# A change to a kernel

A Trainium2 kernel in raw Bass. Each change is traced through the code before it is run; then its result is given, and at the end why.

## The inputs

From the reference program:

~~~python
D_MODEL = 1024
BATCH = 1
SEQ = 1024
DEPTH = 1
HEAD_DIM = 64
MIX_WIDTH = D_MODEL
NSA_HEADS = (MIX_WIDTH // 2) // HEAD_DIM
NSA_KV_GROUPS = 2
NSA_GROUP_SIZE = NSA_HEADS // NSA_KV_GROUPS
NSA_WIDTH = NSA_HEADS * HEAD_DIM
NSA_KV_WIDTH = NSA_KV_GROUPS * HEAD_DIM
CMP_BLOCK = 32
CMP_STRIDE = 16
CMP_HIDDEN = 256
SEL_BLOCK = 64
SEL_TOPK = 16
SEL_FORCE = 1e4
WINDOW = 512
Q_BLOCK = 128
RWKV_HEADS = (MIX_WIDTH - NSA_WIDTH) // HEAD_DIM
RWKV_WIDTH = RWKV_HEADS * HEAD_DIM
DECAY_LORA = 64
AAA_LORA = 64
GATE_LORA = 128
RWKV_GN_EPS = 64e-5
D_FF = 2816
MEM_TOKENS = 256
MEM_HEADS = 4
MEM_HEAD_DIM = D_MODEL // MEM_HEADS
ROPE_THETA = 10000.0
NORM_EPS = 1e-6
NEG_INF = -1e30
NSA_SPLITS = (NSA_WIDTH,) + (NSA_KV_WIDTH,) * 6 + (3 * NSA_HEADS,)
RWKV_SPLITS = (RWKV_WIDTH,) * 3 + (DECAY_LORA, AAA_LORA, GATE_LORA)
NSA_COLS = sum(NSA_SPLITS)
RWKV_COLS = sum(RWKV_SPLITS)
IN_COLS = NSA_COLS + RWKV_COLS
kernel_name = 'hybrid_nsa_rwkv7_macaron_block'
~~~

The reference program's inputs, by name, type and shape:

~~~text
x: float32 [1, 1024, 1024]
mem: float32 [1, 256, 1024]
ffn1_pre_g: float32 [1, 1024]
ffn1_w_gate: float32 [1, 1024, 2816]
ffn1_w_up: float32 [1, 1024, 2816]
ffn1_w_down: float32 [1, 2816, 1024]
ffn1_post_g: float32 [1, 1024]
mix_pre_g: float32 [1, 1024]
w_in: float32 [1, 1024, 3096]
cmp_pe_k: float32 [1, 32, 64]
cmp_w1_k: float32 [1, 2048, 256]
cmp_w2_k: float32 [1, 256, 64]
cmp_pe_v: float32 [1, 32, 64]
cmp_w1_v: float32 [1, 2048, 256]
cmp_w2_v: float32 [1, 256, 64]
nsa_out_g: float32 [1, 512]
rwkv_mu: float32 [1, 1792]
rwkv_w0: float32 [1, 512]
rwkv_w2: float32 [1, 64, 512]
rwkv_a0: float32 [1, 512]
rwkv_a2: float32 [1, 64, 512]
rwkv_g2: float32 [1, 128, 512]
rwkv_k_k: float32 [1, 512]
rwkv_k_a: float32 [1, 512]
rwkv_r_k: float32 [1, 512]
rwkv_gn_g: float32 [1, 512]
rwkv_gn_b: float32 [1, 512]
w_out: float32 [1, 1024, 1024]
mix_post_g: float32 [1, 1024]
mem_pre_g: float32 [1, 1024]
mem_kv_g: float32 [1, 1024]
mem_wq: float32 [1, 1024, 1024]
mem_wk: float32 [1, 1024, 1024]
mem_wv: float32 [1, 1024, 1024]
mem_wo: float32 [1, 1024, 1024]
mem_post_g: float32 [1, 1024]
ffn2_pre_g: float32 [1, 1024]
ffn2_w_gate: float32 [1, 1024, 2816]
ffn2_w_up: float32 [1, 1024, 2816]
ffn2_w_down: float32 [1, 2816, 1024]
ffn2_post_g: float32 [1, 1024]
~~~

## The kernel

This version passes the check below. Parts that the changes do not touch are left out, as marked.

~~~python
from contextlib import ExitStack, contextmanager, nullcontext
import numpy as np
import concourse.bass as bass
from concourse import mybir
P = 128
F32 = mybir.dt.float32
F32R = mybir.dt.float32r
ALU = mybir.AluOpType
ACT = mybir.ActivationFunctionType
AX_X = mybir.AxisListType.X
D = 1024
T = 1024
KD = D // P
# ... lines 14 to 59 left out
    masks, at = {}, SBUF_TOP
# ... lines 61 to 65 left out
    tiles, at = {}, PLACE["fr_lg"]
# ... lines 67 to 91 left out
def down_plan(after):
    engine, takes, needs, lag = {}, {}, {}, {}
    def event(e, eng, us, *after_, late=HOP):
        engine[e], takes[e], needs[e], lag[e] = eng, us, [x for x in after_ if x], late
# ... lines 96 to 131 left out
    for q in range(6):
        for u, fs in enumerate(UNITS_OF):
# ... lines 134 to 136 left out
            prev = order[-1] if order else None
# ... lines 138 to 203 left out
def ffn_products(core, tag, w_gate, w_up, w_down, kept_dram, hi, lo, y, consts, x_in, x_out, post_gain, spare, lo_name, work_name, half_done=None, first_gain=None,
# ... lines 205 to 210 left out
    before, after = first_gain is not None, next_gain is not None
# ... lines 212 to 216 left out
    with core.stage() as ctx:
# ... lines 218 to 236 left out
        def quarter(t, k, h):
            return t[:, 4 * k:4 * k + 4, h * HALF:(h + 1) * HALF]
# ... lines 239 to 254 left out
        split_lo = core.sem(f"{tag}_split_lo")
# ... lines 256 to 341 left out
        def mm_through(q, chunk, half=1):
# ... lines 343 to 402 left out
        def _(sp):
# ... lines 404 to 413 left out
            def home(i, name):
                e, n = STORED[name]
                return kept_dram[bass.ds(i * 8 * P + (2 * e + n) * P, P), :]
# ... lines 417 to 1029 left out
        def _(pe):
# ... lines 1031 to 1137 left out
            def turn(n, src, t):
# ... lines 1139 to 1199 left out
def shape_tables():
    half, NB = 32, 63
# ... lines 1202 to 1225 left out
CH = 64
NCH = T // CH
PAIRS = 4
RW = PAIRS * P
DH = 64
NB = 63
CMP_COL = 5 * P
LEVELS = 5
# ... lines 1234 to 1253 left out
ISSUE = 0.61
# ... lines 1255 to 1263 left out
    for e, before in needs.items():
# ... lines 1265 to 1283 left out
        at, eng = min((max(free[g], min(r.values())), g) for g, r in ready.items() if r)
# ... lines 1285 to 1298 left out
def joint_plan():
    engine, takes, needs = {}, {}, {}
    def event(e, eng, us, *after):
        engine[e], takes[e], needs[e] = eng, us, [x for x in after if x]
# ... lines 1303 to 1325 left out
    for c in range(NCH):
        for n, name in enumerate(PRODUCTS):
            def out_of(x, chunk=c):
# ... lines 1329 to 1341 stand in the diff
                event(("inverse", c), "dve", 1.7, out_of(name))
    event(("root_o",), "act", 1.8, ("exp", 4 * UNITS - 1), ("tile_inv", 1))
# ... lines 1344 to 1346 left out
    for step in range(3):
        event(("mix_y", step), "dve", 1.3, ("mix_y", step - 1) if step else ("root_y", 0))
# ... lines 1349 to 1380 left out
def across_of(hi):
    part = hi[:, 7, :].bitcast(F32).rearrange("p (j x) -> p j x", j=2)
    return [part[:, j, 0:4 * CH].rearrange("p (q w c) -> p q w c", q=2, w=2) for j in range(2)]
def load_queries(sp, g, hi, rot_hi, rot_lo, q_in):
    for w, rot in enumerate((rot_hi, rot_lo)):
        src = rot[g % 2 * 4 * DH:(g % 2 + 1) * 4 * DH, g // 2 * P:(g // 2 + 1) * P].rearrange("(h d) t -> d h t", d=DH)
        for half in range(2):
            sp.dma_start(queries_of(hi)[half * CH:(half + 1) * CH, g % 3, w].bitcast(F32), src).then_inc(q_in[g % 3], 16)
# ... lines 1389 to 1392 left out
def attend_and_recur(core, tag, rot_hi, rot_lo, kc_hi_dram, kc_lo_dram, v_tok, vc_dram, gates,
# ... lines 1394 to 1400 left out
    with core.stage() as ctx:
# ... lines 1402 to 1405 left out
        m_gram, m_lev = (masks[n][:].rearrange("p (w c) -> p w c", c=CH) for n in ("m_gram", "m_lev"))
# ... lines 1407 to 1427 left out
        GB, GK, L, AX = two("GB", 4, CH), two("GK", 2, CH), two("L", CH), two("AX", 2, CH)
        LTm = [sbuf(nc, ctx, f"{tag}_LTm{j}", [P, LEVELS, PAIRS, CH]) for j in range(2)]
# ... lines 1430 to 1449 left out
        copied = core.sems(f"{tag}_copied", 2)
# ... lines 1451 to 1457 left out
        by_dve = core.sems(f"{tag}_by_dve", 2)
# ... lines 1459 to 1462 left out
        mix_rooted, mix_step = core.sem(f"{tag}_mix_rooted"), core.sem(f"{tag}_mix_step")
# ... lines 1464 to 1468 left out
        dn = numbered(["gram_b", "gram_l", "gram_k", *[f"t{lv}" for lv in range(LEVELS - 1)], "tf", "gr_r", "gr"])
        an = numbered(["turn_bk", "ax", *[f"yt{lv}" for lv in range(LEVELS)], "wu", "out", "square", "var"])
        gn = numbered(["one", "start", *[f"lev{lv}" for lv in range(LEVELS)]])
        def through(numbers, c, name):
            return c // 2 * len(numbers) + numbers[name]
        def over_pairs(tile):
            return tile.unsqueeze(1).broadcast_to([P, PAIRS, CH])
        def result(j, at, width=CH):
# ... lines 1477 to 1495 left out
        def _(sp):
# ... lines 1497 to 1502 left out
            for e in plan:
# ... lines 1504 to 1506 left out
                if e[0] == "rw" and e[1] + 2 < NCH and e[2] in ("ax", "s", "out"):
                    c, j, name = e[1], e[1] % 2, e[2]
                    if name == "ax":
                        sp.wait_ge(products[j], through(pn, c, name))
# ... lines 1511 to 1513 left out
                    elif name == "s":
                        sp.wait_ge(products[j], through(pn, c, name))
                        load_op(sp, c + 2, 3, ops, ops_dram, ops_in)
                    else:
                        sp.wait_ge(products[j], through(pn, c, name))
                        load_v(sp, c + 2, V, rv_dram, V_in)
            lead(sp)
        @block.gpsimd
        def _(pool):
# ... lines 1523 to 1526 left out
            pool.wait_ge(levels_in, 32)
# ... lines 1528 to 1534 stand in the diff
                    if u % PAIRS > 1:
                        pool.wait_ge(folded, u // PAIRS * (PAIRS - 1) + u % PAIRS - 1)
                    nc.gpsimd.tensor_tensor(o_sq[:, 0, :], o_sq[:, 0, :], o_sq[:, u % PAIRS, :], ALU.add).then_inc(folded, 1)
                if e[0] == "masked":
                    c, j = e[1], e[1] % 2
                    pool.wait_ge(by_dve[j], through(dn, c, "gram_l"))
                    op(j, T0[j][:], L[j][:], over_pairs(m_one[:]), ALU.mult)
# ... lines 1542 to 1549 stand in the diff
        @block.tensor
        def _(pe):
# ... lines 1552 to 1579 left out
            def turn_probs(n):
                u, f = FILLS[n]
                pe.wait_ge(scaled, steps_through(last_step(u, f)))
                if n:
                    pe.wait_ge(copied[(n - 1) % 2], (n - 1) // 2 + 1)
# ... lines 1585 to 1589 left out
            def values(n):
                u, f = FILLS[n]
                blocks, g = turns(u)[f], u % PAIRS // 2
                pe.wait_ge(copied[n % 2], n // 2 + 1)
# ... lines 1594 to 1611 left out
            def recur(c, name):
                j = c % 2
                def dve(what, chunk=c):
                    pe.wait_ge(by_dve[j], through(dn, chunk, what))
# ... lines 1616 to 1656 left out
                elif name[:2] == "yt":
                    lv = int(name[2:])
# ... lines 1659 to 1726 left out
        def _(act):
# ... lines 1728 to 1777 left out
            for e in plan:
# ... lines 1779 to 1795 left out
                elif e[0] == "root_y":
                    part = y_var[:, :, e[1] * QW:(e[1] + 1) * QW]
# ... lines 1798 to 1800 left out
        def _(dve):
# ... lines 1802 to 1835 left out
                def op(out, in0, in1, how):
                    nc.vector.tensor_tensor(out, in0, in1, how).then_inc(by_dve[j], 1)
# ... lines 1838 to 1862 left out
            for e in plan:
# ... lines 1864 to 1887 left out
                elif e[0] == "mix_y":
                    part, step = yT[:, :, 0:QW], e[1]
# ... lines 1890 to 1903 left out
MIXED, PROJECTED, CHUNKS = 14, 25, 41
# ... lines 1905 to 1925 left out
KINDS, COLS = front_chunks()
def front_plan():
    engine, takes, needs, lag = {}, {}, {}, {}
    at = {kind: c for c, kind in enumerate(KINDS)}
    def event(e, eng, us, *after, late=HOP):
        engine[e], takes[e], needs[e], lag[e] = eng, us, [x for x in after if x], late
# ... lines 1932 to 2014 left out
    for t in range(2):
# ... lines 2016 to 2019 left out
        event(("mlo", t), "dve", 1.4, ("mhi", t), t and ("mlo", 0))
    event(("load_w1", 0), "sp", ISSUE, ("load", 3), late=7.0)
    event(("load_w1", 1), "sp", ISSUE, ("hid", 0), late=14.0)
    for s in range(2):
        event(("spread", s), "sp", 4 * ISSUE, ("evac", MIXED + s), ("gather", 0) if s else ("store_ops", 2), s == 0 and ("res", 2), late=4.5)
        event(("gather", s), "dve", 2.6, ("spread", s), *([("hid", 0)] if s else [("zw", 3), ("rate", 3, 1), ("g", 3, 1)]))
        event(("hid", s), "pe", 8.0, ("gather", s), ("load_w1", s), ("bonus", 3, s), s and ("hid", 0))
        event(("silu", s), "act", 2.0, ("hid", s), s and ("silu", 0))
# ... lines 2028 to 2037 stand in the diff
    return in_order(engine, takes, needs, lag)
def project_and_prepare(core, tag, a, hi, lo, consts, gates, end_decay, rot_hi, rot_lo, v_tok, rv_tok, kc_hi_out, kc_lo_out, vc_out,
                        ops_dram, gate_dram, bonus_dram, mem, km, vm, y, raw_in, kv_stored, split_w, dense_ps, lead, load_masks, first_in):
    nc = core.nc
    ident = consts["ident"]
    plan = front_plan()
# ... lines 2044 to 2050 stand in the diff
        w_hi, w_lo = split_w
        six = sbuf(nc, ctx, f"{tag}_six", [P, 6, T])
# ... lines 2053 to 2059 left out
        w2 = sbuf(nc, ctx, f"{tag}_w2", [P, RW])
        w2_full = sbuf(nc, ctx, f"{tag}_w2_full", [P, RW])
        g2 = sbuf(nc, ctx, f"{tag}_g2", [P, RW])
# ... lines 2063 to 2080 left out
        xs, r_hi, r_lo = six[:, 0:2, :], six[:, 2:4, :], six[:, 4:6, :]
        cos, sin = dec[:, 0, :], dec[:, 1, :]
        w0 = xr[:, 2, 0:RW]
        tri, pairsum = xr[:, 2, RW + P:RW + 3 * P], xr[:, 2, RW + 3 * P:T]
# ... lines 2085 to 2092 left out
        def s(name):
            return core.sem(f"{tag}_{name}")
# ... lines 2095 to 2101 stand in the diff
        w2_zeroed, raised = s("w2_zeroed"), s("raised")
        rate_mm, rate_done, squared, norm_mm, rooted = (s(n) for n in ("rate_mm", "rate_done", "squared", "norm_mm", "rooted"))
# ... lines 2104 to 2107 left out
        rotated, hi_rotated, lo_rotated = s("rotated"), s("hi_rotated"), s("lo_rotated")
# ... lines 2109 to 2111 left out
        slab_in = core.sems(f"{tag}_slab_in", CHUNKS - PROJECTED)
# ... lines 2113 to 2138 left out
        def home(c):
            kind, p = KINDS[c]
            if kind == "lora":
                return lora
            if kind == "gate":
                return glo
            if kind in "krv":
                return krv[:, p % 2, "krv".index(kind), :]
            if kind == "memk":
                return km_sb[p]
            if kind == "memv":
                return vT_sb[:, p, :]
            return xr[:, (c - MIXED) % 3, :]
        @block.sync
        def _(sp):
# ... lines 2154 to 2171 left out
            def load(c):
# ... lines 2173 to 2186 left out
                weights = {"memk": wk_dram, "memv": wv_dram}.get(KINDS[c][0], w_dram)
                if c >= 2:
                    sp.dma_start(raw_of(c), weights[:, :, COLS[c]:COLS[c] + P]).then_inc(raw_in[c % 2] if m < 0 else slab_in[m], 16)
                if c == PROJECTED - 2:
                    for n in range(3):
                        sp.wait_ge(op_stored[n], 16 * PAIRS)
                    for b in range(2):
                        sp.wait_ge(r_stored[b], 32)
# ... lines 2195 to 2213 stand in the diff
            def load_compression():
                for s, name in enumerate("kv"):
                    with nc.allow_non_contiguous_dma("position table per feature"):
                        for par in range(2):
                            src = a[f"cmp_pe_{name}"].rearrange("(j two) d -> two d j", two=2)
                            sp.dma_start(c_pos[par * DH:(par + 1) * DH, s, :], src[par]).then_inc(c_small, 16)
                    sp.dma_start(c_w2[:, s], a[f"cmp_w2_{name}"].rearrange("(m p) d -> p m d", p=P)).then_inc(c_small, 16)
                with nc.allow_non_contiguous_dma("swapped halves"):
                    for q in range(2):
                        sp.dma_start(c_w2s[:, :, q * 32:q * 32 + 32],
                                     a["cmp_w2_k"].rearrange("(m p) d -> p m d", p=P)[:, :, (1 - q) * 32:(1 - q) * 32 + 32]
                                     ).then_inc(c_small, 16)
                sp.dma_start(c_tab[:, 0], a["ccos"]).then_inc(c_small, 16)
                sp.dma_start(c_tab[:, 1], a["csin"]).then_inc(c_small, 16)
            for e in plan:
                if e[0] == "load":
                    load(e[1])
                    load_first(e[1])
                    if e[1] == 0:
                        with nc.allow_non_contiguous_dma("blend per feature"):
                            sp.dma_start(mu[:, 0, :], a["rwkv_mu"].rearrange("(c p) -> p c", p=P)).then_inc(mu_in, 16)
                    elif e[1] == 3:
                        load_small()
# ... lines 2237 to 2242 stand in the diff
                    sp.dma_start(c_w1[:], a["cmp_w1_" + "kv"[e[1]]].rearrange("(j p) m -> p j m", p=P)).then_inc(w1_in, 16)
                elif e[0] == "store_ops":
# ... lines 2245 to 2256 left out
                elif e[0] == "store_v":
# ... lines 2258 to 2260 left out
                    else:
                        sp.wait_ge(wide_read, use_of(("turn", n)) + 1)
# ... lines 2263 to 2283 left out
                elif e[0] == "load_mem":
# ... lines 2285 to 2289 left out
                    sp.dma_start(g_mem, a["mem_kv_g"].rearrange("(o n) -> o n", o=1).broadcast_to([P, D])).then_inc(mem_in, 16)
# ... lines 2291 to 2293 left out
                elif e[0] == "tables":
                    sp.wait_ge(res_done, 16)
                    sp.wait_ge(decay_done, PAIRS)
                    sp.dma_start(cos, a["cos_t"]).then_inc(tables_in, 16)
                    sp.dma_start(sin, a["sin_t"]).then_inc(tables_in, 16)
                elif e[0] == "swap":
# ... lines 2300 to 2302 left out
                    if n >= 2:
                        sp.wait_ge(rotated, 3 * (n - 1))
# ... lines 2305 to 2327 left out
        def _(pool):
            nc.gpsimd.memset(w2_full[64:P, :], 0.0).then_inc(w2_zeroed, 1)
        @block.tensor
        def _(pe):
# ... lines 2332 to 2363 left out
            for e in plan:
# ... lines 2365 to 2387 left out
                        mm.then_inc(mem_turned, 1)
# ... lines 2389 to 2395 stand in the diff
                    for t in range(TT):
                        mm = nc.tensor.matmul(wide_ps[:, of_tile(t)], lora[:, of_tile(t)], w2_full[:, chan], start=True, stop=True)
                    mm.then_inc(wide_mm, 1)
                elif e[0] == "cum":
                    wide_free(e)
                    for t in range(4):
                        mm = nc.tensor.matmul(wide_ps[:, t * 2 * P:(t + 1) * 2 * P], sg[:, of_tile(4 * e[2] + t)], tri, start=True, stop=True)
                    mm.then_inc(wide_mm, 1)
                elif e[0] == "turn":
# ... lines 2405 to 2412 left out
                    for t in range(TT):
                        mm = nc.tensor.transpose(wide_ps[:, of_tile(t)], home(c)[:, of_tile(t)], ident[:])
# ... lines 2415 to 2421 stand in the diff
                    nc.tensor.matmul(half_ps[h][:], w2[64:P, of_tile(p)], lora[64:P, of_half(h)], start=True, stop=True).then_inc(rate_mm, 1)
                elif e[0] == "norm":
# ... lines 2424 to 2426 left out
                    nc.tensor.matmul(half_ps[h][:], pairsum, sq[:, of_half(h)], start=True, stop=True).then_inc(norm_mm, 1)
                elif e[0] == "g":
# ... lines 2429 to 2431 left out
                    nc.tensor.matmul(half_ps[h][:], g2[:, of_tile(p)], glo[:, of_half(h)], start=True, stop=True).then_inc(g_mm, 1)
# ... lines 2433 to 2438 left out
                elif e[0] == "hid":
                    s = e[1]
                    pe.wait_ge(gathered, 4 * s + 4)
                    pe.wait_ge(w1_in, 16 * s + 16)
# ... lines 2443 to 2448 left out
                elif e[0] == "cout":
                    pe.wait_ge(c_small, 160)
# ... lines 2451 to 2462 left out
        def _(act):
# ... lines 2464 to 2489 left out
            for e in plan:
# ... lines 2491 to 2498 left out
                elif e[0] == "evac":
# ... lines 2500 to 2508 left out
                    elif KINDS[c][0] == "mixers":
                        nc.scalar.activation(home(c), dense_ps[:, c % 2, :], ACT.Sigmoid).then_inc(evacuated, 1)
                    else:
                        nc.scalar.copy(home(c), dense_ps[:, c % 2, :]).then_inc(evacuated, 1)
# ... lines 2513 to 2564 left out
                elif e[0] == "tcopy":
                    n = e[1]
                    act.wait_ge(wide_mm, use_of(("turn", n)) + 1)
# ... lines 2568 to 2574 left out
                elif e[0] == "rsig":
                    p, h = e[1], e[2]
# ... lines 2577 to 2588 stand in the diff
                    act.wait_ge(norm_mm, 2 * p + h + 1)
                    nc.scalar.activation(sq[:, of_half(h)], half_ps[h][:], ACT.Sqrt).then_inc(rooted, 1)
# ... lines 2591 to 2605 left out
                elif e[0] == "rhi":
                    n = e[1]
                    act.wait_ge(rotated, 3 * n + 3)
# ... lines 2609 to 2614 left out
                    nc.scalar.copy(r_hi[:, n % 2, :].bitcast(F32R), home(at[("rot", n)])).then_inc(hi_rotated, 1)
        @block.vector
        def _(dve):
# ... lines 2618 to 2623 stand in the diff
                                        pairsum.unsqueeze(1).broadcast_to([P, PAIRS, P]), ALU.mult).then_inc(vec_step, 1)
                dve.wait_ge(vec_step, 3)
# ... lines 2626 to 2632 stand in the diff
                elif e[0] == "w_lo":
                    c = e[1]
# ... lines 2635 to 2638 left out
                elif e[0] == "mix":
# ... lines 2640 to 2642 left out
                    nc.vector.scalar_tensor_tensor(out=home(c)[:, 1:T], in0=dense_ps[:, c % 2, 0:T - 1], scalar=mu[:, 0, z_chunk:z_chunk + 1],
                                                   in1=home(c)[:, 1:T], op0=ALU.mult, op1=ALU.add).then_inc(mixed, 1)
# ... lines 2645 to 2701 left out
                elif e[0] == "vmean":
                    n = e[1]
                    dve.wait_ge(wide_read, use_of(("turn", n)) + 1)
# ... lines 2705 to 2713 left out
                elif e[0] == "bonus":
# ... lines 2715 to 2717 left out
                    dve.wait_ge(wide_mm, use_of(("turn", p)) + 1)
# ... lines 2719 to 2726 left out
                elif e[0] == "gather":
                    s = e[1]
                    dve.wait_ge(c_small, 160)
# ... lines 2730 to 2742 left out
                elif e[0] == "cfin":
                    dve.wait_ge(out_mm, e[1] + 1)
                    if e[1] == 0:
# ... lines 2746 to 2749 left out
                        nc.vector.tensor_copy(kc_parts[:, 0, :].bitcast(F32R), kc[:, 0, :]).then_inc(kc_step, 1)
                        dve.wait_ge(kc_step, 3)
# ... lines 2752 to 2764 stand in the diff
                    n = e[1]
                    dve.wait_ge(hi_rotated, n + 1)
# ... lines 2767 to 2772 left out
                    nc.vector.tensor_tensor(r_lo[:, n % 2, :].bitcast(F32R), home(at[("rot", n)]), r_hi[:, n % 2, :], ALU.subtract).then_inc(lo_rotated, 1)
# ... lines 2774 to 2780 left out
    late = same & (n[:, None] % CH <= n[None, :] % CH)
# ... lines 2782 to 2795 left out
QUARTERS = 4
QW = T // QUARTERS
MH, MD, MT = 4, 256, 256
HIGH_FIRST = 2
def tail_plan():
    engine, takes, needs, lag = {}, {}, {}, {}
    def event(e, eng, us, *after, late=HOP):
        engine[e], takes[e], needs[e], lag[e] = eng, us, [x for x in after if x], late
    def all_(name, *at):
        return [(name, *at, x) for x in range(4)]
    for n in range(QUARTERS):
        event(("load_mix", n), "sp", 1.0 if n else 0.0, n > 2 and ("mix_y", n - 2, 2), n and ("load_w", 4 if n == 1 else KD - 1), late=4.5 if n else 0.0)
        if n:
            if n == 1:
                event(("o_root",), "act", 0.9)
            if n == 3:
                for x in range(2):
                    event(("last_inv", x), "dve", 1.75 if x else 0.9, ("w_lo", 4), x and ("last_inv", 0))
                event(("y_root", n), "act", 1.7, ("o_root",), ("last_inv", 1))
# ... lines 2815 to 2821 stand in the diff
    for m in range(3 * KD):
        st, k = m // KD, m % KD
        event(("load_w", m), "sp", 0.5 if m >= 2 else 0.0, m >= 4 and ("w_lo", m - 4), m and ("load_w", m - 1), late=0.0)
        event(("landed_w", m), "pool", 0.0, ("load_w", m), late=4.5 if m >= 2 else 0.0)
        event(("w_hi", m), "act" if m else "dve", 1.2, ("landed_w", m), m > 1 and ("w_hi", m - 1), st and ("dense", 4 * st - 1, k, 3))
        event(("w_lo", m), "dve", 1.35, ("w_hi", m), m and ("w_lo", m - 1))
    for n in range(12):
# ... lines 2829 to 2844 left out
        for b in range(4):
# ... lines 2846 to 2849 left out
            if st == 1 and i >= 2:
                after += [("turn", 0, x) for x in range(4, TT)]
            if st == 2:
                after += [("score", 15)] + ([("turn", 1, t - 4)] if t >= 4 else [])
            event(("evac", n, b), "dve" if b % 2 else "act", 0.7, ("dense", n, KD - 1, b), *after)
    for r in range(2):
        for t in range(TT):
            n, idx = 8 * r + t // 2, 8 * r + t
# ... lines 2858 to 2864 stand in the diff
            event(("store_x", r, t), "sp", 0.5, ("scale_y", r, t), prev and ("store_x", *prev))
# ... lines 2866 to 2872 stand in the diff
    for j in range(2):
        event(("pair_hi", j), "act", 2.1, ("dense", 11, 1 + 2 * j, 3), ("score", 31))
        event(("pair_lo", j), "dve", 2.5, ("pair_hi", j), ("dense", 11, 3 + 4 * j, 3))
        for k in range(KD):
            first = [("pair_lo", j), ("split_lo", 1, 3)] + ([("evac", 11, 0), ("evac", 11, 2)] if j else [("dense", 11, KD - 1, 3)])
            event(("pair", j, k), "pe", 1.37, *([("pair", j, k - 1)] if k else first), j and k == 0 and ("pair", 0, KD - 1))
    for s in range(32):
        half, b, i = s // 16, s // 4 % 4, s % 4
# ... lines 2881 to 2884 left out
        event(("exp", s), "act", 0.6, ("max", s), s >= 2 and ("turn_p", s - 2), s and ("exp", s - 1), ("sq_y", 0, TT - 1))
        event(("scale", s), "dve", 0.5, ("exp", s), s and ("scale", s - 1))
        event(("turn_p", s), "pe", 0.25, ("scale", s), s and ("copy_p", s - 1))
        before = s >= 4 and i == 0 and ("values", (s - 4) // 16, (s - 4) // 4 % 4 * 2 + 1)
        event(("copy_p", s), "act", 0.5, ("turn_p", s), before)
# ... lines 2890 to 2896 stand in the diff
def early_parts(early):
    return [early[:, n].rearrange("p (a k) f -> p a (k f)", a=2) for n in range(2)]
def memory_tail(core, tag, a, oT, o_ms, yT, y_var, arena, gate_dram, bonus_dram, x1, x2, x3, km, vm, hi, lo, y, consts,
                early, ops, vectors, mix_in, raw_in, gain_in, g_pre_in, pair_in, lead):
# ... lines 2901 to 2906 left out
    with core.stage() as ctx:
# ... lines 2908 to 2931 left out
        def s(name):
# ... lines 2933 to 2939 stand in the diff
        multiplied = s("multiplied")
# ... lines 2941 to 2947 left out
        flipped, copied, valued, o_hi, o_lo = (s(n) for n in ("flipped", "copied", "valued", "o_hi", "o_lo"))
        block = core.block(ctx)
        def quarter(n):
            return slice(n * QW, (n + 1) * QW)
# ... lines 2952 to 2965 left out
        def _(sp):
            for e in plan:
# ... lines 2968 to 2974 stand in the diff
                    m = e[1]
# ... lines 2976 to 2979 left out
                elif e[0] == "load_x":
# ... lines 2981 to 2987 stand in the diff
                        sp.wait_ge(normed, n - 1)
                    if r:
                        sp.wait_ge(x_out[t % 2], 16 * (t // 2 + 1))
                    if n == TT:
                        sp.wait_ge(scaled_y, TT)
# ... lines 2993 to 2999 stand in the diff
                elif e[0] == "store_x":
# ... lines 3001 to 3010 left out
        def _(pe):
# ... lines 3012 to 3019 left out
            def dense(n, k, b):
                st, i = n // 4, n % 4
                if b == 0:
# ... lines 3023 to 3028 left out
                    if st == 2 and i % 2 == 0:
                        pe.wait_ge(o_lo, 8 * (i // 2) + k + 1)
# ... lines 3031 to 3047 left out
            def turn(r, t):
# ... lines 3049 to 3060 left out
            def score(st):
                half, b, i = st // 16, st // 4 % 4, st % 4
# ... lines 3063 to 3081 left out
            def values(half, c):
# ... lines 3083 to 3088 left out
            def pair(j, k):
                if k == 0:
                    pe.wait_ge(pair_lo, 2 * j + 2)
                    if j == 0:
                        pe.wait_ge(lo_done, 2 * (TT + 4))
                        pe.wait_ge(copied, 32)
                        pe.wait_ge(o_lo, 16)
# ... lines 3096 to 3118 left out
        def take(eng, copy, n, b):
            st, i, t = n // 4, n % 4, 2 * (n % 4) + b // 2
            eng.wait_ge(multiplied, 4 * n + b + 1)
            if st == 0:
                if n == 0:
                    eng.wait_ge(mix_lo[0], QUARTERS)
# ... lines 3125 to 3139 left out
        def _(act):
# ... lines 3141 to 3145 left out
            for e in plan:
                if e[0] == "o_root":
                    nc.scalar.activation(o_ms[:, QW:3 * QW], o_ms[:, QW:3 * QW], ACT.Sqrt).then_inc(o_root, 1)
                elif e[0] == "y_root":
                    n = e[1]
                    act.wait_ge(last_inverted, 2)
                    nc.scalar.activation(y_var[:, :, quarter(n)], y_var[:, :, quarter(n)], ACT.Sqrt).then_inc(y_root, 1)
                    nc.scalar.activation(o_ms[:, quarter(n)], o_ms[:, quarter(n)], ACT.Sqrt).then_inc(o_root, 1)
                elif e[0] == "mix_hi":
                    part, n = e[1], e[2]
                    if part == 0:
                        if n:
                            act.wait_ge(mixed_o, PAIRS * n)
# ... lines 3159 to 3165 stand in the diff
                    st, k = m // KD, m % KD
                    act.wait_ge(raw_in[m % 4], 16 * (m // 4 + 1))
# ... lines 3168 to 3214 left out
                elif e[0] == "copy_p":
# ... lines 3216 to 3219 left out
                    nc.scalar.copy(probT[:, :, of_tile(st % 4)], t_ps[:, 0:MT].rearrange("p (c t) -> p c t", c=2)).then_inc(copied, 1)
                elif e[0] == "o_hi":
                    half, c = e[1], e[2]
                    act.wait_ge(valued, 8 * half + c + 1)
                    nc.scalar.copy(hi[:, c, half_of(half)], o_ps[:]).then_inc(o_hi, 1)
        @block.vector
        def _(dve):
# ... lines 3227 to 3230 left out
            for e in plan:
                if e[0] == "mix_o":
                    n = e[1]
                    if n != 2:
                        dve.wait_ge(o_root, 1 if n == 1 else 2)
                    for pair in range(PAIRS):
                        nc.vector.scalar_tensor_tensor(out=oT[:, pair, quarter(n)], in0=oT[:, pair, quarter(n)], scalar=gain[:, pair:pair + 1],
                                                       in1=o_ms[:, quarter(n)], op0=ALU.mult, op1=ALU.mult).then_inc(mixed_o, 1)
                elif e[0] == "mix_y":
                    n, step = e[1], e[2]
                    part = yT[:, :, quarter(n)]
# ... lines 3242 to 3254 stand in the diff
                    chunks = slice(part * PAIRS, (part + 1) * PAIRS)
                    dve.wait_ge(mix_hi[part], n + 1)
                    nc.vector.tensor_tensor(lo[:, chunks, quarter(n)], (oT, yT)[part][:, :, quarter(n)], hi[:, chunks, quarter(n)].bitcast(F32),
                                            ALU.subtract).then_inc(mix_lo[part], 1)
                elif e[0] == "last_inv":
                    for_last = y_var[:, :, T - CH:T] if e[1] else o_ms[:, T - P:T]
# ... lines 3261 to 3331 left out
                elif e[0] == "o_lo":
                    half, c = e[1], e[2]
# ... lines 3334 to 3336 left out
def block_kernel(nc, a, out):
# ... lines 3338 to 3354 left out
    with ExitStack() as ctx:
# ... lines 3356 to 3359 left out
        with ExitStack() as mixer:
# ... lines 3361 to 3415 left out
            y_var, o_ms = arena[:, 0:PAIRS, :], arena[:, PAIRS, :]
            early = sbuf(nc, mixer, "early", [P, 2, KD, 2 * P])
            attend_and_recur(core, "ar", rot_hi, rot_lo, kc_hi, kc_lo, v_tok, vc, gates,
                             ops_dram, rv_tok, end_decay, consts, f, hi, oT, o_ms, yT, y_var, ops, ops_in, keys_in, q_in, kv_stored, early, vectors, mix_in, gain_in, first_mix, masks=masks, masks_in=masks_in, first=first, first_in=first_in)
# ... lines 3420 to 3446 left out
~~~

## The check

Each version is built for the chip and then run in the instruction-level simulator with its race detector on. The run must end, and the outputs must be finite and agree with the reference within bounds. A version can fail by a data race, a semaphore race, a deadlock, NaN or inf, wrong values, a read of memory that it has not written, or a refusal by the build. The simulator fills memory that was never written with NaN and refuses most reads of bytes that still belong to an earlier tile.

## Change 1, to the kernel above

~~~diff
--- before.py
+++ after.py
@@ -1329,13 +1329,16 @@
                 return chunk >= 0 and ("out_of", chunk, x)
             before = {"gram_b": [out_of("var", c - 2)],
                       "yt0": [out_of("ax"), ("masked", c)],
+                      "yt1": [out_of("t0"), ("levels", c) if c < 2 else ("masked", c)],
                       "s": [out_of("gr"), out_of("s", c - 1)],
                       "var": [("square", c)]}.get(name, [n and out_of(PRODUCTS[n - 1])])
             event(("rw", c, name), "pe", ON_PE.get(name, 0.47), *before)
             event(("out_of", c, name), "dve" if name in TO_DVE else "act", OUT_OF.get(name, 0.58), ("rw", c, name),
                   name == "s" and c and ("rw", c - 1, "out"))
             if name == "gram_b":
-                event(("masked", c), "pool", 4.6, out_of(name))
+                event(("masked", c), "pool", 4.6 if c >= 2 else 2.0, out_of(name))
+                if c < 2:
+                    event(("levels", c), "pool", 2.8, ("masked", 1), ("out_of", 1, "gram_k"), c and ("levels", 0))
             if name == "out":
                 event(("square", c), "act", 0.4, out_of(name))
             if name == "var":
@@ -1528,7 +1531,15 @@
             pool.wait_ge(eye_in, 16)
             def op(j, out, in0, in1, how):
                 nc.gpsimd.tensor_tensor(out, in0, in1, how).then_inc(by_pool[j], 1)
+            def levels(c):
+                j = c % 2
+                for lv in range(1, LEVELS):
+                    op(j, LTm[j][:, lv], GB[j][:, :, 0, :], over_pairs(m_lev[:, lv, :]), ALU.mult)
             for e in plan:
+                if e[0] == "levels":
+                    if e[1] == 0:
+                        pool.wait_ge(by_dve[1], through(dn, 1, "gram_k"))
+                    levels(e[1])
                 if e[0] == "fold":
                     u = e[1]
                     pool.wait_ge(o_read, 2 * u + 2)
@@ -1542,8 +1553,8 @@
                     op(j, LTm[j][:, 0], GB[j][:, :, 0, :], over_pairs(m_lev[:, 0, :]), ALU.mult)
                     pool.wait_ge(by_pool[j], through(gn, c, "one"))
                     op(j, T0[j][:], T0[j][:], over_pairs(eye[:]), ALU.add)
-                    for lv in range(1, LEVELS):
-                        op(j, LTm[j][:, lv], GB[j][:, :, 0, :], over_pairs(m_lev[:, lv, :]), ALU.mult)
+                    if c >= 2:
+                        levels(c)
                     if c == 0:
                         pool.wait_ge(decay_in, 32)
                         nc.gpsimd.tensor_copy(end_decay[:, 2:4, 0:NCH:2], decay_x[:, :, 0:NCH:2]).then_inc(decay_set, 1)
@@ -2028,10 +2039,13 @@
         event(("cout", s), "pe", 1.0, ("silu", s), s and ("cout", 0))
         event(("cfin", s), "dve", 0.3 if s else 1.2, ("cout", s), s and ("cfin", 0))
         event(("store_c", s), "sp", ISSUE * (2 - s), ("cfin", s), late=3.0)
+    event(("lead",), "sp", 7 * ISSUE, ("store_rot", 4), ("store_rot", 5), ("load", len(KINDS) - 1), ("mm", PROJECTED - 1, 1))
     event(("tables",), "sp", 2 * ISSUE, ("res", 3), late=5.0)
     for n in range(6):
         event(("swap", n), "sp", 4 * ISSUE, ("evac", at[("rot", n)]), *([("rot", n - 2)] if n >= 2 else [("store_ops", 3), ("bsum", 3, 1)]), late=4.0)
-        event(("rot", n), "dve", 3.8, ("swap", n), ("tables",), n and ("rot", n - 1), n == 3 and ("mlo", 1))
+        for step in range(2):
+            event(("turning", n, step), "dve", 1.25, ("swap", n), ("tables",), ("turning", n, 0) if step else n and ("rot", n - 1), n == 3 and ("mlo", 1))
+        event(("rot", n), "dve", 1.25, ("turning", n, 1))
         event(("rhi", n), "act", 1.2, ("rot", n), n and ("rhi", n - 1), *([("store_rot", n - 2)] if n >= 2 else [("store_ops", 3), ("cum", 3, 1)]))
         event(("rlo", n), "dve", 1.3, ("rhi", n), *([("store_rot", n - 2)] if n >= 2 else [("bfin", 3), ("store_gate", 3)]))
         event(("store_rot", n), "sp", 2 * ISSUE, ("rlo", n), late=5.0)
@@ -2044,7 +2058,7 @@
     at = {kind: c for c, kind in enumerate(KINDS)}
     DH, G, NB, HID, ST = 64, 2, 63, 256, 16
     NC = G * NB
-    SMALL = 16 * 12
+    RANKS, SMALL = 16 * 6, 16 * 6
     with core.stage() as ctx:
         raw = y[:, 0:2, :].rearrange("p a (k n) -> p a k n", n=P)
         krv = y[:, 2:8, :].rearrange("p (a n) t -> p a n t", n=3)
@@ -2095,7 +2109,7 @@
         v_summed, v_centered = s("v_summed"), s("v_centered")
         swapped, spread_in = (core.sems(f"{tag}_{n}", 2) for n in ("swapped", "spread_in"))
         mem_h, mem_l = lo[:, :, 0:2 * P], lo[:, :, 2 * P:4 * P]
-        mu_in, small_in, w1_in, c_small, tables_in = s("mu_in"), s("small_in"), s("w1_in"), s("c_small"), s("tables_in")
+        ranks_in, mu_in, small_in, w1_in, c_small, tables_in = s("ranks_in"), s("mu_in"), s("small_in"), s("w1_in"), s("c_small"), s("tables_in")
         vec_step, hi_split, lo_split, multiplied, evacuated, mixed = (
             s(n) for n in ("vec_step", "hi_split", "lo_split", "multiplied", "evacuated", "mixed"))
         wide_mm, wide_read, squashed = s("wide_mm"), s("wide_read"), s("squashed")
@@ -2195,19 +2209,19 @@
                 if c in (PROJECTED - 2, PROJECTED):
                     for n in range(4):
                         lead(sp, "op", (c - PROJECTED + 2) * 2 + n)
-                if c == CHUNKS - 1:
+            def load_keys_first():
                     for b in range(2):
                         sp.wait_ge(rot_stored[b], 96)
                     sp.wait_ge(multiplied, PROJECTED)
                     for which in (("across", 0), ("queries", 0), ("keys", 0), ("keys", 1), ("queries", 1), ("across", 1), ("queries", 2)):
                         lead(sp, *which)
             def load_small():
-                sp.dma_start(w2_full[0:64, :], a["rwkv_w2"]).then_inc(small_in, 16)
-                sp.dma_start(w2[64:P, :], a["rwkv_a2"]).then_inc(small_in, 16)
-                sp.dma_start(g2[:], a["rwkv_g2"]).then_inc(small_in, 16)
-                sp.dma_start(w0, a["rwkv_w0"].rearrange("(o n) -> o n", o=1).broadcast_to([P, RW])).then_inc(small_in, 16)
-                sp.dma_start(tri, a["tri_decay"]).then_inc(small_in, 16)
-                sp.dma_start(pairsum, a["pairsum"]).then_inc(small_in, 16)
+                sp.dma_start(w2_full[0:64, :], a["rwkv_w2"]).then_inc(ranks_in, 16)
+                sp.dma_start(w2[64:P, :], a["rwkv_a2"]).then_inc(ranks_in, 16)
+                sp.dma_start(g2[:], a["rwkv_g2"]).then_inc(ranks_in, 16)
+                sp.dma_start(w0, a["rwkv_w0"].rearrange("(o n) -> o n", o=1).broadcast_to([P, RW])).then_inc(ranks_in, 16)
+                sp.dma_start(tri, a["tri_decay"]).then_inc(ranks_in, 16)
+                sp.dma_start(pairsum, a["pairsum"]).then_inc(ranks_in, 16)
                 with nc.allow_non_contiguous_dma("vectors per channel"):
                     for n, v in enumerate(("a0", "k_k", "k_a", "r_k", "gn_g", "gn_b")):
                         sp.dma_start(vecs[:, n, :], a[f"rwkv_{v}"].rearrange("(c p) -> p c", p=P)).then_inc(small_in, 16)
@@ -2237,6 +2251,8 @@
                         load_compression()
                     elif e[1] == 6:
                         load_masks(sp)
+                elif e[0] == "lead":
+                    load_keys_first()
                 elif e[0] == "load_w1":
                     if e[1]:
                         sp.wait_ge(hid_mm, 1)
@@ -2389,7 +2405,7 @@
                 elif e[0] == "zw":
                     p = e[1]
                     chan = of_tile(p)
-                    pe.wait_ge(small_in, SMALL)
+                    pe.wait_ge(ranks_in, RANKS)
                     pe.wait_ge(squashed, 1)
                     pe.wait_ge(w2_zeroed, 1)
                     wide_free(e)
@@ -2415,7 +2431,7 @@
                     mm.then_inc(wide_mm, 1)
                 elif e[0] == "rate":
                     p, h = e[1], e[2]
-                    pe.wait_ge(small_in, SMALL)
+                    pe.wait_ge(ranks_in, RANKS)
                     pe.wait_ge(mixed, 1)
                     if p:
                         pe.wait_ge(bonus_read, 2 * p - 1 + h)
@@ -2577,12 +2593,16 @@
                     act.wait_ge(rate_mm, 2 * p + h + 1)
                     if p:
                         act.wait_ge(op_stored[1], 16 * p)
+                    if p == 0 and h == 0:
+                        act.wait_ge(small_in, SMALL)
                     nc.scalar.activation(rate[:, of_half(h)], half_ps[h][:], ACT.Sigmoid, bias=vecs[:, 0, p:p + 1]).then_inc(rate_done, 1)
                 elif e[0] == "sq":
                     p = e[1]
                     act.wait_ge(mixed, at[("k", p)] + 1)
                     if p:
                         act.wait_ge(sum_mm, 2 * p)
+                    if p == 0:
+                        act.wait_ge(small_in, SMALL)
                     nc.scalar.activation(sq, krv[:, p % 2, 0, :], ACT.Square, scale=vecs[:, 1, p:p + 1]).then_inc(squared, 1)
                 elif e[0] == "root":
                     p, h = e[1], e[2]
@@ -2618,6 +2638,7 @@
             dve.wait_ge(mu_in, 16)
             nc.vector.tensor_scalar(mu[:, 1, :], mu[:, 0, :], -1.0, 1.0, ALU.mult, ALU.add).then_inc(vec_step, 1)
             def first_steps():
+                dve.wait_ge(ranks_in, RANKS)
                 dve.wait_ge(small_in, SMALL)
                 nc.vector.tensor_scalar(one_ka[:], vecs[:, 2, :], -1.0, 1.0, ALU.mult, ALU.add).then_inc(vec_step, 1)
                 nc.vector.tensor_tensor(rk_sum[:], vecs[:, 3, :].unsqueeze(2).broadcast_to([P, PAIRS, P]),
@@ -2626,7 +2647,7 @@
             for e in plan:
                 if e[0] == "zadd":
                     p = e[1]
-                    dve.wait_ge(small_in, SMALL)
+                    dve.wait_ge(ranks_in, RANKS)
                     dve.wait_ge(wide_mm, use_of(("zw", p)) + 1)
                     tiles = wide_ps[:].rearrange("p (t c) -> p t c", c=P)
                     nc.vector.tensor_tensor(tiles, tiles, w0[:, of_tile(p)].unsqueeze(1).broadcast_to([P, TT, P]), ALU.add).then_inc(raised, 1)
@@ -2752,13 +2773,18 @@
                         nc.vector.tensor_tensor(kc_parts[:, 1, :].bitcast(F32R), kc[:, 0, :], kc_parts[:, 0, :], ALU.subtract).then_inc(kc_step, 1)
                     else:
                         nc.vector.tensor_copy(vc[:], half_ps[1][0:NB, 0:P].rearrange("p (g d) -> p g d", g=G)).then_inc(vc_done, 1)
+                elif e[0] == "turning":
+                    n = e[1]
+                    x = home(at[("rot", n)])
+                    if e[2] == 0:
+                        dve.wait_ge(tables_in, 32)
+                        dve.wait_ge(swapped[n % 2], 64 * (n // 2 + 1))
+                        nc.vector.tensor_tensor(x, x, cos, ALU.mult).then_inc(rotated, 1)
+                    else:
+                        nc.vector.tensor_tensor(xs[:, n % 2, :], xs[:, n % 2, :], sin, ALU.mult).then_inc(rotated, 1)
                 elif e[0] == "rot":
                     n = e[1]
                     x = home(at[("rot", n)])
-                    dve.wait_ge(tables_in, 32)
-                    dve.wait_ge(swapped[n % 2], 64 * (n // 2 + 1))
-                    nc.vector.tensor_tensor(x, x, cos, ALU.mult).then_inc(rotated, 1)
-                    nc.vector.tensor_tensor(xs[:, n % 2, :], xs[:, n % 2, :], sin, ALU.mult).then_inc(rotated, 1)
                     dve.wait_ge(rotated, 3 * n + 2)
                     nc.vector.tensor_tensor(x, x, xs[:, n % 2, :], ALU.add).then_inc(rotated, 1)
                 elif e[0] == "rlo":
@@ -2815,7 +2841,8 @@
             event(("mix_o", n), "dve", 1.9, ("y_root", n) if n == 3 else ("o_root",), n > 1 and ("mix_o", n - 1))
             for step in range(3):
                 event(("mix_y", n, step), "dve", 1.3, n == 3 and ("y_root", n), n == 1 and ("w_lo", 1), step == 1 and ("load_mix", n),
-                      ("mix_y", n, step - 1) if step else n > 1 and ("mix_y", n - 1, 2))
+                      step == 1 and n == 2 and ("mix_y", 3, 0), step == 2 and ("mix_y", n, 1), step == 1 and ("mix_y", n, 0),
+                      n > 1 and step < 2 and ("mix_y", n - 1, 2 * step))
         for part, source in enumerate((("mix_o", n), ("mix_y", n, 2)) if n else (None, None)):
             event(("mix_hi", part, n), "act", 1.2, source, n and ("mix_hi", part, n - 1))
             event(("mix_lo", part, n), "dve", 1.3, ("mix_hi", part, n), n and ("mix_lo", part, n - 1))
@@ -2858,7 +2885,7 @@
             prev = (r, t - 1) if t else (0, TT - 1) if r else None
             two = (r, t - 2) if t >= 2 else (0, TT - 2 + t) if r else None
             event(("load_x", r, t), "sp", 0.5, two and ("stored", *two), two and ("xn", *two), prev and ("load_x", *prev),
-                  idx == 0 and ("mix_y", QUARTERS - 1, 0), idx == 2 and ("mix_y", QUARTERS - 1, 2), idx == 0 and ("load_w", KD - 1), r and ("stored", 0, t), late=5.0 if idx < 2 else 3.0)
+                  idx == 0 and ("mix_y", QUARTERS - 1, 0), idx == 2 and ("mix_y", QUARTERS - 1, 2), idx == 0 and ("load_w", KD - 1), r and ("stored", 0, t), late=6.5 if idx < 2 else 3.0)
             event(("sq_y", r, t), "act", 1.6, ("evac", n, t % 2 * 2), ("evac", n, t % 2 * 2 + 1), prev and ("sq_y", *prev),
                   r and ("turn_p", 31), two and ("scale_y", *two))
             event(("scale_y", r, t), "dve", 2.9, ("sq_y", r, t), ("load_x", r, t), prev and ("scale_y", *prev))
@@ -2866,7 +2893,8 @@
             event(("stored", r, t), "sp", 0.0, ("store_x", r, t), late=3.0)
             event(("sq_x", r, t), "act", 1.6, ("scale_y", r, t), prev and ("sq_x", *prev), two and ("xn", *two))
             event(("xn", r, t), "dve", 1.4 if r else 0.9, ("sq_x", r, t), prev and ("xn", *prev))
-            event(("turn", r, t), "pe", 0.95, ("xn", r, t), prev and ("split_lo", *prev), r and ("exp", 31),
+            event(("there", r, t), "pool", 0.0, ("xn", r, t), late=1.0)
+            event(("turn", r, t), "pe", 0.95, ("there", r, t), prev and ("split_lo", *prev), r and ("exp", 31),
                   *([] if prev else [("evac", 1, 0), ("evac", 1, 1)]))
             event(("hi", r, t), "act", 1.3, ("turn", r, t), prev and ("hi", *prev))
             event(("split_lo", r, t), "dve", 1.5, ("hi", r, t), prev and ("split_lo", *prev))
@@ -2890,7 +2918,8 @@
     for half in range(2):
         for c in range(8):
             prev = (half, c - 1) if c else (0, 7) if half else None
-            event(("values", half, c), "pe", 1.75, ("copy_p", half * 16 + c // 2 * 4 + 3), prev and ("o_lo", *prev))
+            event(("copied", half, c), "pool", 0.0, ("copy_p", half * 16 + c // 2 * 4 + 3), late=1.0)
+            event(("values", half, c), "pe", 1.75, ("copied", half, c), prev and ("o_lo", *prev))
             event(("o_hi", half, c), "act", 0.65, ("values", half, c), prev and ("o_hi", *prev), ("dense", 5 + 2 * half, KD - 1, 3))
             event(("o_lo", half, c), "dve", 0.75, ("o_hi", half, c), prev and ("o_lo", *prev))
     return in_order(engine, takes, needs, lag)
@@ -2933,7 +2962,7 @@
             return core.sem(f"{tag}_{name}")
         pair_hi, pair_lo = s("pair_hi"), s("pair_lo")
         rows_in, gains2_in, kv_in = s("rows_in"), s("gains2_in"), s("kv_in")
-        o_root, y_root, mixed_o, mix_step = (s(n) for n in ("o_root", "y_root", "mixed_o", "mix_step"))
+        o_root, y_root, mixed_o, mix_step, unvaried = (s(n) for n in ("o_root", "y_root", "mixed_o", "mix_step", "unvaried"))
         mix_hi, mix_lo = ([s(f"{name}_{part}") for part in "oy"] for name in ("mix_hi", "mix_lo"))
         hi_split, lo_split, w_used = s("hi_split"), s("lo_split"), s("w_used")
         first_split, last_inverted = s("first_split"), s("last_inverted")
@@ -2968,7 +2997,7 @@
                 if e[0] == "load_mix":
                     n = e[1]
                     if n > 2:
-                        sp.wait_ge(mix_step, 3 * (n - 2))
+                        sp.wait_ge(mix_step, 2 * (n - 2))
                     for dst, src in ((gate, gate_dram), (bonus, bonus_dram)) if n else ():
                         sp.dma_start(dst[n % 2], src.rearrange("(q p) t -> p q t", p=P)[:, :, quarter(n)]).then_inc(mix_in[n % 2], 16)
                 elif e[0] == "load_w":
@@ -2981,7 +3010,7 @@
                     r, t = e[1], e[2]
                     n = TT * r + t
                     if n == 0:
-                        sp.wait_ge(mix_step, 3 * QUARTERS - 5)
+                        sp.wait_ge(unvaried, QUARTERS - 1)
                         sp.dma_start(rows[:, 0, :], a["mix_post_g"].rearrange("(o n) -> o n", o=1).broadcast_to([P, D])).then_inc(rows_in, 16)
                     if n >= 2:
                         sp.wait_ge(x_out[n % 2], 16 * (n // 2))
@@ -2993,7 +3022,7 @@
                         sp.dma_start(rows[:, 0, :], a["mem_post_g"].rearrange("(o n) -> o n", o=1).broadcast_to([P, D])).then_inc(gains2_in, 16)
                     sp.dma_start(x[:, n % 2, :], sources[r][of_tile(t), :]).then_inc(x_in[n % 2], 16)
                     if n == 1:
-                        sp.wait_ge(mix_step, 3 * QUARTERS - 3)
+                        sp.wait_ge(mix_step, 2 * QUARTERS - 2)
                         sp.dma_start(kT, km.rearrange("(c p) t -> p c t", p=P)).then_inc(kv_in, 16)
                         sp.dma_start(v, vm.rearrange("(k p) c -> p k c", p=P)).then_inc(kv_in, 16)
                         sp.dma_start(rows[:, 1, :], a["ffn2_pre_g"].rearrange("(o n) -> o n", o=1).broadcast_to([P, D])).then_inc(gains2_in, 16)
@@ -3159,7 +3188,7 @@
                         nc.scalar.copy(hi[:, 0:PAIRS, quarter(n)], oT[:, :, quarter(n)]).then_inc(mix_hi[0], 1)
                     else:
                         if n:
-                            act.wait_ge(mix_step, 3 * n)
+                            act.wait_ge(mix_step, 2 * n)
                         nc.scalar.copy(hi[:, PAIRS:KD, quarter(n)], yT[:, :, quarter(n)]).then_inc(mix_hi[1], 1)
                 elif e[0] == "w_hi" and e[1]:
                     m = e[1]
@@ -3242,13 +3271,13 @@
                     if step == 0:
                         if n == 3:
                             dve.wait_ge(y_root, 1)
-                        nc.vector.tensor_tensor(part, part, y_var[:, :, quarter(n)], ALU.mult).then_inc(mix_step, 1)
+                        nc.vector.tensor_tensor(part, part, y_var[:, :, quarter(n)], ALU.mult).then_inc(unvaried, 1)
                     elif step == 1:
                         dve.wait_ge(mix_in[n % 2], 32 * (n // 2 + 1))
-                        dve.wait_ge(mix_step, 3 * n - 2)
+                        dve.wait_ge(unvaried, n)
                         nc.vector.tensor_tensor(part, part, gate[n % 2], ALU.mult).then_inc(mix_step, 1)
                     else:
-                        dve.wait_ge(mix_step, 3 * n - 1)
+                        dve.wait_ge(mix_step, 2 * n - 1)
                         nc.vector.tensor_tensor(part, part, bonus[n % 2], ALU.add).then_inc(mix_step, 1)
                 elif e[0] == "mix_lo":
                     part, n = e[1], e[2]
~~~

### Trace

1. Diff in order.
- joint_plan: event ("levels", c) on pool for c < 2; "yt1" names it.
- Pool code: levels(c) makes LTm 1..4 of parity j; chunks 0 and 1 run it later, after a wait on by_dve[1].
- front_plan: ("lead",), and ("turning", n, step) split from rot.
- small_in (12 DMAs) becomes ranks_in and small_in. Act and DVE gain waits.
- SP: the key loads leave load(CHUNKS-1) for load_keys_first.
- DVE: the cos and sin products move to turning.
- tail_plan: mix_y is regrouped; late of load_x; pool delays "there" and "copied".
- memory_tail: step 0 counts on unvaried, steps 1 and 2 on mix_step; five waits are renumbered.

2. Pool counts. gn has seven names: one, start, lev0 to lev4. masked issues three counted ops (T0 product, LTm 0, T0 add), and levels issues four. For chunk 0, by_pool[0] reaches 3, then 7 after levels(0). Chunk 1 does the same on by_pool[1]. Can masked(2) reach by_pool[0] before levels(0), so that its counts stand for the wrong op? gram_b of chunk 2 needs out_of("var", 0), which comes after yt1 of chunk 0, which needs ("levels", 0). masked(2) is therefore later, and waits through(gn, 2, "one") = 8, which is 7 + 1. masked(3) follows levels(1) by the same path. levels(1) and masked(2) may swap, but use different parities.

3. Does levels(0) read good data? It reads GB[0] slot 0. masked(0), earlier on Pool, waited through(dn, 0, "gram_l"), which exceeds gram_b. For GB[1], masked(1) waited likewise, and both levels events come after it. GB[0] is rewritten only by chunk 2, after chunk 0's yt levels; the PE lines that wait on by_pool are left out, but the count of lev4 is still 7. No Pool op reads LTm across cores here: each op is elementwise on its own partitions and levels reads only GB and masks. Operands stay in SBUF, so GpSimd may use them.

4. Can the Pool wait on gram_k of chunk 1 block a cycle? The plan gives levels(0) both ("masked", 1) and ("out_of", 1, "gram_k"). gram_b(1) has out_of("var", -1), which is False. Nothing printed in chunk 1's path to gram_k needs chunk 0's levels. Every real wait here has a plan edge, so a common order serves.

5. ranks_in. load_small issues w2_full, w2, g2, w0, tri, pairsum: 6 × 16 = 96 = RANKS. The loop over six vectors gives small_in 96 = SMALL. The names that PE reads (w2_full, w2, g2, tri, pairsum) are all ranks; zw and rate wait 96. cum follows zw, since it takes the squashed result. norm follows rate in the printed event roles, and its own hidden waits are not judged.

6. Who reads vecs without PE's old cover? Act reads vecs[:, 0] in rsig and vecs[:, 1] in sq. Both now wait SMALL on the first use: p == 0 and h == 0, and p == 0. Later uses are later on Act's queue. DVE's first_steps reads vecs and pairsum; it waits both semaphores. zadd reads w0 and waits RANKS. Where first_steps is called is left out. Closed for the printed readers.

7. Key loads. Old: inside load(40). New: ("lead",) needs store_rot 4 and 5, load 40 and the last projection mm. At run time SP waits rot_stored[b] ≥ 96: three stores per parity at 32 each, the last being 4 and 5, issued before it. multiplied ≥ 25 matches mm(24, 1). The memory waits before the DMAs are kept unchanged, so hi is still free. The deeper body indentation under def is legal Python. Whether the "mm" key has that form is in omitted lines.

8. Rotation. n = 0: turning 0 gives rotated 1, turning 1 gives 2, rot waits 2 and gives 3. n = 1: 4, 5, wait 5, 6. n = 5: 16, 17, wait 17, 18. Plan edges make turning(n,0) follow rot(n-1), and turning(n,1) follow turning(n,0), so no count can swap. The sin product lost no wait: tables_in and swapped are waited in step 0 on the same queue. The add reads both products after waiting 3n + 2, which covers the DVE same-engine hazard of the Trainium skill's "VectorE: DVE Perf Modes". swap(n) waiting 3(n-1) and rhi waiting 3n + 3 still agree.

9. mix_y counts, n = 1..3. Plan: step 0 chains on step 0 of n-1; step 1 on (n,0) and (n-1,2); step 2 on (n,1). unvaried: 1, 2, 3. mix_step: n=1 gives 1, 2; n=2 gives 3, 4; n=3 gives 5, 6. Step 1 waits unvaried ≥ n: 1, 2, 3. Step 2 waits 2n-1: 1, 3, 5. mix_hi waits 2, 4, 6. load_mix(3) waits 2, when quarter 1's gate[1] and bonus[1] are both read. The kT load waits 6, all quarters. All agree.

10. load_x(0) waited 7, which implied quarters 1 and 2 done; now unvaried ≥ 3 implies only the three y_var products. Does something overwritten there belong to gate[0] or bonus[0], still unread by (2,1) and (2,2)? It writes rows[:,0] and x. The old threshold 7 was exactly the last y_var product; kT and v waited for the end. By sizes, y_var is 4 × 4 KiB = 16 KiB, as are rows plus x (8 + 8), and gate plus bonus are 16 KiB, as are kT plus v. That fits x and rows over y_var, but the placement lines are left out. Nothing printed shows an overlap with gate[0].

11. Deadlock over load_x(0,1): at n == 1 SP waits mix_step ≥ 6, while the plan puts that edge only on idx 2. If load_mix(2) or load_mix(3) stood behind it on SP, it would hang. mix_y(3,0) no longer follows (1,2) or (2,2). Times: load_mix(1) needs load_w(4) and lands about 5.5 later. mix_y(3,0) needs landed_w(4) at 4.5, then w_hi 1.2, w_lo 1.35, last_inv 2.65, y_root 1.7, over 11 plus hops. mix_y(1,1) and (1,2) take 2.6 from about 5.5, so load_mix(3) is normally ready first. load_mix(2) needs only load_w(7), which load_x(0) needs too. The scheduler's choice rule is left out, so this stays possible but unlikely.

12. Cycle through mix_y(2,1) → (3,0) → y_root → last_inv → w_lo(4) → load_w(4) → w_lo(0): none returns to mix_y(2,1). At st 0, w_hi needs no dense. "there", "copied" and "lead" have no branch on the other engines. They only shift the order, and their chains keep turn and values behind xn and copy_p.

13. Weighing: all counts and new waits agree. The riskiest new access is the rows[:,0] and x load under the weaker wait; `sp.wait_ge(unvaried, QUARTERS - 1)` closes it as far as it lies over y_var. The remaining risks are that overlay and the SP order in step 11. The forecast is a pass.

Verdict before the run: it passes the check (chance of passing: 80 in 100).

### Result

The version passed the check.

## Why change 1 passed

A near version deadlocked:

~~~text
DeadlockException: Deadlock detected!
simulate(): machine quiescent with 5 timeline(s) still parked — deadlock:
  Core 0: SP waits for an instruction of its own.
  The program has branches, so an instruction said to be still to come may never run.
  Core 0: SP is stuck at I-3936 (EventSemaphore, just before kernel.py:1368): fr_rot_stored1 (Sem185) is 64 and must be >= 96. SP I-3961 (DMACopy, kernel.py:2329) would add 16, but comes 24 instructions after this wait, on the same engine; 1 more instruction would add to it.
[cut]
~~~

From that version to this one:

~~~diff
--- before.py
+++ after.py
@@ -2040,4 +2040,5 @@
         event(("cfin", s), "dve", 0.3 if s else 1.2, ("cout", s), s and ("cfin", 0))
         event(("store_c", s), "sp", ISSUE * (2 - s), ("cfin", s), late=3.0)
+    event(("lead",), "sp", 7 * ISSUE, ("store_rot", 4), ("store_rot", 5), ("load", len(KINDS) - 1), ("mm", PROJECTED - 1, 1))
     event(("tables",), "sp", 2 * ISSUE, ("res", 3), late=5.0)
     for n in range(6):
@@ -2209,5 +2210,5 @@
                     for n in range(4):
                         lead(sp, "op", (c - PROJECTED + 2) * 2 + n)
-                if c == CHUNKS - 1:
+            def load_keys_first():
                     for b in range(2):
                         sp.wait_ge(rot_stored[b], 96)
@@ -2251,4 +2252,6 @@
                     elif e[1] == 6:
                         load_masks(sp)
+                elif e[0] == "lead":
+                    load_keys_first()
                 elif e[0] == "load_w1":
                     if e[1]:
~~~

The easiest break was SP's wait on its own stores. `load_keys_first` waits `sp.wait_ge(rot_stored[b], 96)` for both parities. Each `store_rot` costs `2 * ISSUE` in the plan, and the counts fit two DMAs of 16: parity 1 has n = 1, 3, 5, so 3 × 32 = 96. The last 32 come from `store_rot` 5, which SP itself must issue, so the wait must stand after it in SP's program.

In the near version the wait sat inside `load(c)` under `if c == CHUNKS - 1:`, wherever the plan put that load. The message shows SP stuck with `fr_rot_stored1` at 64, needing 96. I-3961, which would add 16, comes later on SP, and one more instruction would add to it. Those two are likely the DMAs of `store_rot` 5; the message names no event.

Here `event(("lead",), "sp", ...)` lists `("store_rot", 4)` and `("store_rot", 5)`, and the wait runs only in the `e[0] == "lead"` branch. A plan order that respects its edges therefore issues both stores first. The edge to `("load", len(KINDS) - 1)` keeps the key loads after the last weight load. The rule comes from the code and the message: an engine cannot pass a wait whose remaining increments it issues later itself.

On a chip. No chip run of this version is shown, and a pass in the simulator leaves that open.

The trace in hindsight. The forecast was right. Step 7 decided it: it tied the 96 to `store_rot` 4 and 5, "issued before it", by the new event's edges. It did not ask what the old place inside `load(40)` would do once the rotation was split. One number is false. Step 1, "five waits are renumbered": six waits in `memory_tail` change, four staying on `mix_step` and two moving to `unvaried`. The pass settles, for the simulated run, the step 10 doubt about the overlay of `rows` and `x` and the step 11 doubt about SP order. Both rested on left-out placement and scheduler lines, and step 11's timing was an estimate. Step 7 also left the form of the "mm" key to omitted lines.

To carry over. When a planned queue's events are split or retimed, find each wait on a semaphore that the same engine's later instructions raise. Check that the event holding the wait comes in the plan after every event of that engine that issues increments the waited count needs; plan edges, direct or through other events, make sure of that.
